# A change to a kernel

A Trainium2 kernel in raw Bass. Each change is traced through the code before it is run; then its result is given, and at the end why.

## The inputs

From the reference program:

~~~python
D_MODEL = 1024
BATCH = 1
SEQ = 256
DEPTH = 1
DEC_BATCH = 1
DEC_SEQ = 512
PAST_LEN = 128
GRID_W = 64
MIX_WIDTH = D_MODEL
NA_HEADS = 8
NA_HEAD_DIM = 64
NA_WIDTH = NA_HEADS * NA_HEAD_DIM
NA_ROWS = 8
NA_COLS = 16
RET_HEADS = 4
RET_HEAD_DIM = 128
RET_WIDTH = RET_HEADS * RET_HEAD_DIM
RET_CHUNK = 128
ROPE_BASE = 10000.0
IN_COLS = 3 * NA_WIDTH + 4 * RET_WIDTH
PEER_HEADS = 8
PEER_QDIM = 256
PEER_HALF = PEER_QDIM // 2
N_KEYS = 128
N_EXPERTS = N_KEYS * N_KEYS
PEER_TOPK = 16
PEER_BLOCK = 128
EPS = 1e-6
kernel_name = 'hymba_na_retnet_peer_encoder'
_drawn_inputs = setup_inputs
def setup_inputs(seed: int = 0) -> dict:
    key = jax.random.key(seed)
    ks = jax.random.split(key, 16)
    f32 = jnp.float32
    base = 1.0 - 2.0 ** (-5.0 - jnp.arange(RET_HEADS, dtype=f32))
    logit = jnp.log(base) - jnp.log1p(-base)
    return {
        'x_prompt': jax.random.normal(ks[0], (BATCH, SEQ, D_MODEL), f32),
        'x_sample': jax.random.normal(ks[1], (DEC_BATCH, DEC_SEQ, D_MODEL), f32),
        'norm1_g': 1.0 + 0.02 * jax.random.normal(ks[2], (DEPTH, D_MODEL), f32),
        'w_in': jax.random.normal(ks[3], (DEPTH, D_MODEL, IN_COLS), f32) * D_MODEL ** -0.5,
        'na_rpb': 0.1 * jax.random.normal(ks[4], (DEPTH, NA_HEADS, 2 * NA_ROWS - 1, 2 * NA_COLS - 1), f32),
        'ret_decay_fwd': logit[None, :] + 0.1 * jax.random.normal(ks[5], (DEPTH, RET_HEADS), f32),
        'ret_decay_bwd': logit[None, :] + 0.1 * jax.random.normal(ks[6], (DEPTH, RET_HEADS), f32),
        'ret_norm_g': 1.0 + 0.02 * jax.random.normal(ks[7], (DEPTH, RET_WIDTH), f32),
        'w_out': jax.random.normal(ks[8], (DEPTH, MIX_WIDTH, D_MODEL), f32) * MIX_WIDTH ** -0.5,
        'norm2_g': 1.0 + 0.02 * jax.random.normal(ks[9], (DEPTH, D_MODEL), f32),
        'peer_w_q': jax.random.normal(ks[10], (DEPTH, D_MODEL, PEER_HEADS * PEER_QDIM), f32) * D_MODEL ** -0.5,
        'peer_sub_keys': jax.random.normal(ks[11], (DEPTH, PEER_HEADS, 2, N_KEYS, PEER_HALF), f32) * PEER_HALF ** -0.5,
        'peer_u': jax.random.normal(ks[12], (DEPTH, N_EXPERTS, D_MODEL), f32) * D_MODEL ** -0.5,
        'peer_v': 0.5 * jax.random.normal(ks[13], (DEPTH, N_EXPERTS, D_MODEL), f32),
        'final_g': 1.0 + 0.02 * jax.random.normal(ks[14], (D_MODEL,), f32),
    }
def setup_inputs(seed=0):
    import zlib
    import numpy as np
    out = dict(_drawn_inputs(seed))
    spreads = {}
    factors = {}
    for name, (base, spread) in spreads.items():
        noise = np.random.default_rng([zlib.crc32(name.encode()), seed]).standard_normal(out[name].shape)
        drawn = base * np.exp(spread * noise) if base else spread * noise
        out[name] = __import__('jax').numpy.asarray(drawn.astype(out[name].dtype))
    for name, factor in factors.items():
        out[name] = (out[name] * factor).astype(out[name].dtype)
    return out
~~~

## The kernel

This version passes the check below. Parts that the changes do not touch are left out, as marked.

~~~python
import math
from contextlib import ExitStack
import concourse.bass as bass
import numpy as np
from concourse import mybir
F32 = mybir.dt.float32
F32R = mybir.dt.float32r
U32 = mybir.dt.uint32
ALU = mybir.AluOpType
ACT = mybir.ActivationFunctionType
AX = mybir.AxisListType
P = 128
D_MODEL = 1024
SEQ, DEC_SEQ = 256, 512
NT = (SEQ + DEC_SEQ) // P
TOK = NT * P
HALF = TOK // 2
TPH = NT // 2
KD = D_MODEL // P
GRID_W = 64
NA_HEADS, NA_DIM, NA_COLS, NA_ROWS = 8, 64, 16, 8
RET_HEADS, RET_DIM = 4, 128
WIDTH = 512
PEER_HEADS, TOPK, N_KEYS = 8, 16, 128
EPS = 1e-6
SEQS = [(0, SEQ // P), (SEQ // P, DEC_SEQ // P)]
C_NA_QK, C_NA_V, C_RET_QK, C_RET_V, C_RET_G, C_OUT, C_WQ, C_END = 0, 8, 12, 20, 24, 28, 36, 52
RING = 4
AHEAD = 3
BAND_ROWS = 14
DIFF = 896
EARLY_ROWS = [6] * NT + [4]
EARLY = sum(EARLY_ROWS)
STORES = 4
# ... lines 35 to 48 left out
def encoder_program(nc, a):
    KB = 1024
    base0 = -(-nc.sbuf_base // 32) * 32
    ctx = ExitStack()
    with ctx:
# ... lines 54 to 59 left out
        ht_hi = sb("ht_hi", 0, [P, KD, TOK], F32R)
        ht_lo = sb("ht_lo", 24 * KB, [P, KD, TOK], F32R)
        at = 48 * KB
        small = {}
        for name, cols in (("ident", 128), ("iota", 128), ("g1", KD), ("g2", KD), ("dec_f", 4), ("dec_b", 4),
                           ("lg", 8), ("lgt", 40), ("ssq", 3 * NT), ("ms", 3 * NT), ("rms", 3 * NT),
                           ("rstd", 3 * NT), ("mx", UNITS), ("nmx", UNITS), ("psum_", UNITS), ("prec", UNITS),
                           ("winmask", GRID_W)):
# ... lines 68 to 72 left out
        mix = sb("mix", A0, [P, NT, D_MODEL])
        x2 = sb("x2", A0, [P, NT, D_MODEL])
# ... lines 75 to 78 left out
        na_qk = sb("na_qk", R0, [P, 8, TOK])
        ret_v = sb("ret_v", R0, [P, NT, WIDTH])
        ret_gate = sb("ret_gate", R0 + 12 * KB, [P, NT, WIDTH])
        ret_qk = sb("ret_qk", R0 + 24 * KB, [P, 8, TOK])
        x_again = sb("x_again", R0 + 24 * KB, [P, NT, D_MODEL])
        W0 = R0 + 48 * KB
        h_tile = sb("h_tile", W0, [P, 2, D_MODEL])
# ... lines 86 to 93 left out
        dmat = sb("dmat", W0 + 16 * KB, [P, 2, DIFF])
# ... lines 95 to 104 left out
        q_t = sb("q_t", R0, [P, 16, TOK])
# ... lines 106 to 137 left out
        act_g = sb("act_g", W0 + 3 * KB, [P, 2, HALF])
        w_f = sb("w_f", W0 + 6 * KB, [P, 2, HALF])
        w_hi = sb("w_hi", W0 + 9 * KB, [P, 2, HALF], F32R)
        w_lo = sb("w_lo", W0 + 12 * KB, [P, 2, HALF], F32R)
        v_lo = sb("v_lo", W0 + 15 * KB, [P, 4, 1024], F32R)
# ... lines 143 to 160 stand in the diff
        gate_in = [S["g_in0"], S["g_in1"]]
        act_in, early_out = [S["act_in0"], S["act_in1"]], [S["early_out0"], S["early_out1"]]
        ITERS, EARLY_ITERS = N_KEYS // 4, EARLY // 4
# ... lines 164 to 171 left out
        def tile_cols(t):
            return slice(t * P, (t + 1) * P)
        def half_cols(m):
            return slice(m * HALF, (m + 1) * HALF)
        def is_token_major(c):
# ... lines 177 to 187 stand in the diff
        for h, q in ret_units:
            att_first.append(att_first[-1] + SEQS[q][1])
        block = ctx.enter_context(nc.Block())
# ... lines 191 to 207 stand in the diff
            def load_u(row, par):
                sp.dma_start(raw[:, par, :], a["experts"][row, 0]).then_inc(u_in[par], 16)
            def load_v(row, par):
                sp.dma_start(raw[:, 2 + par, :], a["experts"][row, 1]).then_inc(v_in[par], 16)
            for par in range(2):
                sp.wait_ge(S["lo_ready"], C_END - RING + par + 1)
                load_u(par, par)
            for t in range(1, NT):
                sp.wait_ge(S["s_evac"], 4 * t + 4)
# ... lines 217 to 222 stand in the diff
            load_scores(1)
            def store_gates(t, first, n, done):
                sp.dma_start(a["gates"][bass.ds(first, n), :, tile_cols(t)].rearrange("i j t -> j i t"),
                             stage[:, bass.ds(first, n)]).then_inc(done, 16)
            PART = N_KEYS // STORES
# ... lines 228 to 244 left out
                    sp.wait_ge(S["tk_first"], 4 * t + 4)
                    load_scores(t + 1)
# ... lines 247 to 252 stand in the diff
                sp.wait_ge(early_out[m], 16 * EARLY)
            def load_gates(i, e, par):
                sp.dma_start(g_in[:, par, :], a["gates"][row_of(i, e), :, half_cols(half_of(e))]
# ... lines 256 to 260 left out
            sp.wait_ge(S["g_first"], 16)
            sp.wait_ge(S["g_out"], 16 * GATE_STORES)
            for e in range(2):
                load_gates(0, e, e)
# ... lines 265 to 273 stand in the diff
                if not (end and e >= 6):
                    sp.wait_ge(S["w_ready"], i * 8 + (e + 1))
# ... lines 276 to 281 left out
                if par == 1 and not (end and not early):
                    sp.wait_ge(S["v_lo"], row + 1)
# ... lines 284 to 298 stand in the diff
            for e in range(8):
                step(EARLY_ITERS - 1, e, early=e < 6)
# ... lines 301 to 305 left out
            for t in range(NT):
                sp.wait_ge(S["y_out"], t + 1)
                sp.dma_start(a["y"][t], x2[:, t, :]).then_inc(S["late_in"], 16)
            sp.wait_ge(S["late_in"], 16 * NT)
        @block.gpsimd
        def _(pool):
            steps = Steps(pool, S["pool_step"])
            steps.add(pool.memset(s["ident"][:, :], 0.0))
            pool.iota(s["iota"][:, :], [[1, P]], base=0, channel_multiplier=0,
                      allow_small_or_imprecise_dtypes=True).then_inc(S["pool_const"], 1)
            steps.settle()
            pool.affine_select(out=s["ident"][:, :], in_=s["ident"][:, :], compare_op=ALU.not_equal, fill=1.0,
                               base=0, pattern=[[-1, P]], channel_multiplier=1).then_inc(S["pool_const"], 1)
            for dst, src in ((s["g1"], a["g1"]), (s["g2"], a["g2"]), (s["winmask"], a["winmask"])):
                pool.dma_start(dst[:, :], src).then_inc(S["const_in"], 16)
            pool.dma_start(s["dec_f"][:, :], a["dec_f"].partition_broadcast(P)).then_inc(S["const_in"], 16)
            pool.dma_start(s["dec_b"][:, :], a["dec_b"].partition_broadcast(P)).then_inc(S["const_in"], 16)
            pool.wait_ge(S["const_in"], 80)
# ... lines 324 to 333 left out
            for dst, src in ((cos, a["cos"]), (sin, a["sin"]), (diff, a["diff"]), (perm, a["perm"])):
                pool.dma_start(dst[:, :], src).then_inc(S["mid_in"], 16)
            pool.dma_start(ngain[:, :], a["ret_norm"].partition_broadcast(P)).then_inc(S["mid_in"], 16)
            pool.wait_ge(S["mid_in"], 80)
            pool.wait_ge(S["t_evac"], 32)
            for r in range(16):
                if r >= 2:
                    pool.wait_ge(S["rot_done"], r - 1)
                pool.tensor_tensor(rot_cos[:, r % 2], ret_qk[:, r // 2, half_cols(r % 2)],
                                   cos[:, half_cols(r % 2)], ALU.mult).then_inc(S["rot_c"], 1)
            for t in range(NT):
                pool.wait_ge(S["gate_silu"], t + 1)
                pool.tensor_tensor(ret_gate[:, t], ret_gate[:, t], ngain[:, :], ALU.mult
                                   ).then_inc(S["gate_ready"], 1)
            pool.wait_ge(S["src_ready"], 3 * NT)
            pool.wait_ge(S["tr_done"], 3 * NT)
            pool.dma_start(keys_t[:, :, :], a["keys"]).then_inc(S["keys_in"], 16)
            def decode(t):
                pool.wait_ge(S["tk_pos"], t + 1)
                keys = tif[:, t % 2].rearrange("p (h two) k -> p h two k", two=2)
                for k, one in enumerate((one1, one2)):
                    o4 = one[:, :, :].rearrange("p (h k) j -> p h k j", h=PEER_HEADS)
                    pool.tensor_tensor(o4, o4, keys[:, :, k, None, :].broadcast_to([P, PEER_HEADS, TOPK, TOPK]),
                                       ALU.mult).then_inc(S["one_ready"], 1)
            def hold(ready, n):
                pool.wait_ge(ready, n)
# ... lines 360 to 366 left out
            def lo(which, row, par, slot):
                hold(S[which + "_hi"], row + 1)
                hi_part, lo_part = split[which]
                pool.tensor_tensor(lo_part[:, slot], raw[:, par if which == "u" else 2 + par],
                                   hi_part[:, slot].bitcast(F32), ALU.subtract).then_inc(S[which + "_lo"], 1)
            def gated(t):
                with pool.Fori(0, P // (4 * HOT)) as i:
                    for k in range(HOT):
                        hold(S["hot_ready"], i * HOT + (32 * t + k + 1))
                        pool.tensor_tensor(hot_a[:, k], hot_a[:, k],
                                           idx_t[:, 2, t % 2, bass.ds(i * (4 * HOT) + 4 * k, 4), None
                                                 ].broadcast_to([P, 4, P]), ALU.mult).then_inc(S["hot_gated"], 1)
# ... lines 379 to 398 left out
            pool.wait_ge(S["g_first"], 16 * STORES)
# ... lines 400 to 410 left out
        def _(act):
            def hi(c):
                act.wait_ge(raw_in[c % RING], 16 * (c // RING + 1))
# ... lines 414 to 462 stand in the diff
                act.wait_ge(S["v_done"], t + 1)
                act.activation(mix[:, t, WIDTH:], ps[:, 2 + t, :], ACT.Copy).then_inc(S["v_evac"], 1)
            for n in range(UNITS + 2):
                if n < UNITS:
                    L = SEQS[seq_of(n % NT)][1] * P
# ... lines 468 to 487 left out
            for g in range(2):
                for c in range(C_RET_V + 4 * g, C_RET_G + 4 * g):
                    if c + AHEAD < C_OUT:
                        hi(c + AHEAD)
                for t in range(NT):
                    act.wait_ge(S["v_done"], NT * (g + 1) + t + 1)
                    if g == 0:
# ... lines 495 to 504 stand in the diff
                               ps[:, 6 + r % 2, 0:n * P].rearrange("p (t e) -> p t e", t=n),
# ... lines 506 to 523 stand in the diff
            def early_row(i, par, first, last):
                for m in range(2):
# ... lines 526 to 548 left out
            def hi(which, par, n, slot):
                act.wait_ge((u_in if which == "u" else v_in)[par], n)
                act.activation(split[which][0][:, slot], raw[:, par if which == "u" else 2 + par], ACT.Copy
                               ).then_inc(S[which + "_hi"], 1)
            row = 0
            for t, rows in enumerate(EARLY_ROWS):
# ... lines 555 to 566 left out
                else:
                    act.wait_ge(S["tk_diff"], t + 1)
                    act.activation(gexp[:, t % 2], gexp[:, t % 2], ACT.Exp).then_inc(S["tk_exp"], 1)
                if t >= 2:
                    act.wait_ge(S["g_out"], 16 * (STORES * (t - 1) if t < NT else GATE_STORES))
# ... lines 572 to 575 left out
            def step(i, e, early, end=False):
# ... lines 577 to 585 left out
                act.activation(w_hi[:, par], w_f[:, par], ACT.Copy).then_inc(S["w_hi_ready"], 1)
# ... lines 587 to 594 left out
            act.wait_ge(S["g_first"], 16 * STORES)
# ... lines 596 to 600 left out
            with act.Fori(EARLY_ITERS, ITERS - 1) as i:
                for e in range(8):
# ... lines 603 to 609 stand in the diff
                for k, (l, r) in enumerate(((lhs[0], rhs[0]), (lhs[0], rhs[1]), (lhs[1], rhs[0]))):
# ... lines 611 to 629 stand in the diff
                    if n >= 2:
                        pe.wait_ge(S["t_evac"], n - 1)
                for e in range(8 * part, 8 * part + 8):
# ... lines 633 to 639 stand in the diff
                g, cc, sl = v_group(c), c % 4, c % RING
                pe.wait_ge(S["lo_ready"], c + 1)
                for t in range(NT):
                    for kk in range(2):
                        k, cols = 2 * cc + kk, slice(kk * 512, kk * 512 + 512)
                        last = exact(ps[:, 2 + t, :], (ht_hi[:, k, tile_cols(t)], ht_lo[:, k, tile_cols(t)]),
                                     (sp_hi[:, sl, cols], sp_lo[:, sl, cols]), k == 0, k == KD - 1)
                    if cc == 3:
                        last.then_inc(S["v_done"], 1)
# ... lines 649 to 657 stand in the diff
            for c in range(C_NA_V, C_RET_QK):
                v_chunk(c)
            pe.wait_ge(S["t_evac"], 2 * C_NA_V)
            pe.wait_ge(S["v_evac"], NT)
            for n in range(UNITS + 2):
                if n < UNITS:
                    h, t = n // NT, n % NT
                    t0, nt = SEQS[seq_of(t)]
                    part = slice(64 * (h % 2), 64 * (h % 2) + 64)
# ... lines 667 to 671 left out
                if 1 <= n <= UNITS:
                    u = n - 1
                    nt = SEQS[seq_of(u % NT)][1]
# ... lines 675 to 681 left out
                if n >= 2:
                    u = n - 2
                    h, t = u // NT, u % NT
                    t0, nt = SEQS[seq_of(t)]
# ... lines 686 to 688 left out
                    for k in range(nt):
                        last = pe.matmul(ps[:, 6 + u % 2, 0:NA_DIM], na_pt[:, u % 2, tile_cols(k)],
                                         mix[:, t0 + k, WIDTH + h * NA_DIM:WIDTH + (h + 1) * NA_DIM],
                                         start=k == 0, stop=k == nt - 1)
                    last.then_inc(S["na_summed"], 1)
# ... lines 694 to 706 stand in the diff
                    pe.matmul(ps[:, r % 2, 0:HALF], perm[:, :], ret_qk[:, r // 2, half_cols(r % 2)],
# ... lines 708 to 722 stand in the diff
                    pe.wait_ge(S["ret_copied"], r - 1)
                for t in range(nt):
                    for k in range(nt):
                        last = pe.matmul(ps[:, 6 + r % 2, tile_cols(t)], att[:, r % 2, k, tile_cols(t)],
# ... lines 727 to 741 stand in the diff
            def turn_choice(t):
                pe.wait_ge(S["tk_chosen"], t + 1)
# ... lines 744 to 746 left out
                    last = pe.transpose(ps[:, 6, tile_cols(k)], chosen[:, k, :], s["ident"][:, :])
# ... lines 748 to 783 left out
            pe.wait_ge(S["t_evac"], 64)
# ... lines 785 to 813 left out
            def add_experts(i, e):
# ... lines 815 to 817 left out
                for t in range(TPH):
                    w = (w_hi[:, par, tile_cols(t)], w_lo[:, par, tile_cols(t)])
                    if par == 0 and positive(i * 12 + (3 * (e // 2) - 2 + t)):
                        pe.wait_ge(S["y_added"], i * 12 + (3 * (e // 2) - 2 + t))
                    for c in range(2):
                        cols = slice(c * 512, c * 512 + 512)
# ... lines 824 to 842 left out
        def _(dve):
            steps = Steps(dve, S["dve_step"])
            def lo(c):
# ... lines 846 to 857 stand in the diff
                src, col = (mix, t) if n == 0 else (x2, NT + t)
                tt = n * NT + t
                if t >= 2:
                    dve.wait_ge(S["tr_done"], tt - 1)
                dve.tensor_scalar(h_tile[:, t % 2], src[:, t, :], s["rstd"][:, col:col + 1], None, ALU.mult
                                  ).then_inc(S["src_ready"], 1)
            def turned_lo(n, t, gain):
                tt = n * NT + t
                dve.wait_ge(S["hi_evac"], tt + 1)
                bank = 2 + 2 * (tt % 2)
                for k in range(KD):
# ... lines 869 to 879 stand in the diff
                dve.wait_ge(S["const_in"], 80)
                for k, src in enumerate((s["dec_f"], s["dec_b"])):
                    steps.add(dve.tensor_copy(d[:, 4 * k:4 * k + 4], src[:, :]))
                steps.settle()
                dve.tensor_scalar(y, d, -1.0, None, ALU.mult).then_inc(S["dve_step"], 1)
# ... lines 885 to 904 left out
                steps.add(dve.tensor_tensor(acc, acc, z, ALU.mult))
                steps.add(dve.tensor_scalar(y, d, 0.0, None, ALU.min))
                steps.settle()
# ... lines 908 to 921 stand in the diff
                lo(c + AHEAD)
            for c in range(C_NA_V, C_RET_QK):
                lo(c + AHEAD)
            for n in range(UNITS + 2):
# ... lines 926 to 944 left out
                if n >= 2:
# ... lines 946 to 951 left out
                    dve.tensor_scalar(mix[:, t, h * NA_DIM:(h + 1) * NA_DIM], ps[:, 6 + u % 2, 0:NA_DIM],
                                      s["prec"][:, u:u + 1], None, ALU.mult).then_inc(S["na_out"], 1)
                if n < UNITS and n % 6 == 1:
                    lo(C_RET_QK + n // 6 + AHEAD)
            dve.wait_ge(S["mid_in"], 80)
            for c in range(C_RET_V, C_OUT):
                if c + AHEAD < C_OUT:
                    lo(c + AHEAD)
                for r in (2 * (c - C_RET_V), 2 * (c - C_RET_V) + 1):
                    dve.wait_ge(S["rot_mm"], r + 1)
                    dve.tensor_tensor(rot_sin[:, r % 2], ps[:, r % 2, 0:HALF], sin[:, half_cols(r % 2)],
                                      ALU.mult).then_inc(S["rot_s"], 1)
# ... lines 964 to 967 left out
            def decay_argument(h):
                steps.add(dve.tensor_scalar(back[:, :], diff[:, :], 0.0, s["lg"][:, 4 + h:5 + h], ALU.min, ALU.mult))
                steps.add(dve.tensor_scalar(dmat[:, h % 2], diff[:, :], 0.0, s["lg"][:, h:h + 1], ALU.max, ALU.mult))
                steps.settle()
                dve.tensor_tensor(dmat[:, h % 2], dmat[:, h % 2], back[:, :], ALU.add
# ... lines 973 to 985 stand in the diff
                for k in range(nt):
                    dve.wait_ge(S["ret_qk_done"], att_first[r] + k + 1)
                    off = 384 - k * P
# ... lines 989 to 994 stand in the diff
                last.then_inc(S["ret_stat"], 1)
            dve.wait_ge(S["ret_stat"], len(ret_units))
            for k in range(NT * RET_HEADS):
# ... lines 998 to 1000 left out
            dve.tensor_scalar(ret_rs[:, :], mv[:, :, 1], EPS, None, ALU.add).then_inc(S["ret_var"], 1)
            dve.wait_ge(S["ret_sd"], 1)
            steps.add(dve.reciprocal(ret_rs[:, :], ret_std[:, :]))
            steps.settle()
            dve.wait_ge(S["ret_copied"], len(ret_units))
            dve.wait_ge(S["gate_ready"], NT)
            for t in range(NT):
                for h in range(RET_HEADS):
                    o = mix[:, t, WIDTH + h * P:WIDTH + (h + 1) * P]
                    k = t * RET_HEADS + h
                    last = dve.tensor_scalar(o, o, mv[:, k, 0:1], ret_rs[:, k:k + 1], ALU.subtract, ALU.mult)
                steps.add(last)
# ... lines 1013 to 1033 stand in the diff
            turned_lo(2, NT - 1, s["g2"])
            for c in range(C_WQ, C_END - AHEAD):
                lo(c + AHEAD)
            def best_keys(t):
# ... lines 1038 to 1133 left out
            dve.wait_ge(S["lo_ready"], C_END)
# ... lines 1135 to 1156 left out
            def add_sums(i, e):
                if isinstance(i, int) and i == 0:
                    dve.wait_ge(x2_in[half_of(e + 7)], 16)
                for t in range(TPH):
# ... lines 1161 to 1164 left out
                    last.then_inc(S["y_added"], 1)
            def step(i, e, early):
# ... lines 1167 to 1174 left out
                dve.tensor_tensor(w_f[:, par], act_g[:, par], g_in[:, par], ALU.mult).then_inc(S["w_ready"], 1)
# ... lines 1176 to 1185 left out
            with dve.Fori(EARLY_ITERS, ITERS - 1) as i:
                for e in range(8):
                    step(i, e, False)
# ... lines 1189 to 1197 stand in the diff
def shape_constants():
    f = np.float32
# ... lines 1200 to 1225 left out
    cut = [w[:, 512 * k:512 * k + 512] for k in range(7)]
# ... lines 1227 to 1243 left out
def kernel(**inputs):
# ... lines 1245 to 1248 left out
    for name, v in laid_out(**{k: np.asarray(x) for k, x in inputs.items()}).items():
        arrays[f"in_{name}"] = v
        aps[name] = nc.dram_tensor(f"in_{name}", v.shape, mybir.dt.from_np(v.dtype), kind="ExternalInput").ap()
    aps["gates"] = nc.dram_tensor("gates", (N_KEYS, N_KEYS, TOK), F32, kind="Internal").ap()
    aps["early"] = nc.dram_tensor("early", (EARLY, 2, P, HALF), F32, kind="Internal").ap()
    aps["scores"] = nc.dram_tensor("scores", (NT, P, 16, N_KEYS), F32, kind="Internal").ap()
    aps["x2_park"] = nc.dram_tensor("x2_park", (P, NT, D_MODEL), F32, kind="Internal").ap()
    aps["y"] = nc.dram_tensor("out_y", (NT, P, D_MODEL), F32, kind="ExternalOutput").ap()
# ... lines 1257 to 1260 left out
~~~

## The check

Each version is built for the chip and then run in the instruction-level simulator with its race detector on. The run must end, and the outputs must be finite and agree with the reference within bounds. A version can fail by a data race, a semaphore race, a deadlock, NaN or inf, wrong values, a read of memory that it has not written, or a refusal by the build. The simulator fills memory that was never written with NaN and refuses most reads of bytes that still belong to an earlier tile.

## Change 1, to the kernel above

~~~diff
--- before.py
+++ after.py
@@ -143,18 +143,19 @@
         split = {"u": (u_hi, u_lo), "v": (v_hi, v_lo)}
         ps = ctx.enter_context(nc.psum_tensor("ps", [P, 8, 512], F32))
         S = {n: sem(n) for n in (
-            "pool_const", "const_in", "x_in", "mid_in", "late_in", "raw_in0", "raw_in1", "raw_in2", "raw_in3",
+            "pool_const", "const_in", "x_in0", "x_in1", "mid_in", "late_in", "raw_in0", "raw_in1", "raw_in2", "raw_in3",
             "hi_ready", "lo_ready", "v_used", "ss_done", "ms_ready", "rms_ready", "src_ready", "tr_done",
             "hi_evac", "lo_evac", "t_done", "t_evac", "v_done", "v_evac", "band_in0", "band_in1", "band_ready",
             "na_scored", "na_max", "na_exp", "na_turned", "na_copied", "na_summed", "na_out",
             "rot_mm", "rot_c", "rot_s", "rot_done", "decay_arg", "decay_ready", "ret_qk_done", "ret_att",
-            "ret_o", "ret_stat", "ret_copied", "ret_var", "ret_sd", "gate_silu", "gate_ready", "xa_in",
+            "ret_o", "na_tr", "na_hi", "na_lo", "ret_stat", "ret_copied", "ret_var", "ret_sd", "gate_silu", "gate_ready", "xa_in",
             "dve_step", "pool_step", "sc_done", "tk_first", "tk_second", "tk_diff", "tk_exp", "tk_pos",
             "one_ready", "tk_chosen", "idx_turned", "idx_ready", "x2_out", "hot_ready", "hot_gated",
             "gate_mm", "gate_evac", "g_out", "g_first", "x2_in0", "x2_in1", "s_evac", "park0", "park1", "s_in", "keys_in", "fg_in", "lg_arg", "pool_pass", "lg_exp",
             "u_in0", "u_in1", "v_in0", "v_in1", "g_in0", "g_in1", "act_in0", "act_in1", "early_out0", "early_out1", "u_hi", "u_lo", "v_hi", "v_lo",
             "a_done", "gelu_done", "w_ready", "w_hi_ready", "w_lo_ready", "y_done", "y_added", "y_out")}
         raw_in = [S[f"raw_in{i}"] for i in range(RING)]
+        x_in = [S["x_in0"], S["x_in1"]]
         band_in = [S["band_in0"], S["band_in1"]]
         park, x2_in = [S["park0"], S["park1"]], [S["x2_in0"], S["x2_in1"]]
         u_in, v_in = [S["u_in0"], S["u_in1"]], [S["v_in0"], S["v_in1"]]
@@ -177,11 +178,16 @@
             return C_NA_V <= c < C_RET_QK or C_RET_V <= c < C_WQ
         def t_index(c):
             return c if c < C_NA_V else c - 4 if c < C_RET_V else c - 20
+        def t_number(c, m):
+            k = t_index(c)
+            return 2 * k + m if k not in (0, 1, 16, 17) else 2 * (k - k % 2) + 2 * m + k % 2
+        def first_order(c):
+            return [(c, 0), (c + 1, 0), (c, 1), (c + 1, 1)]
         def v_group(c):
             return {C_NA_V: 0, C_RET_V: 1, C_RET_G: 2, C_OUT: 3, C_OUT + 4: 4}[c - c % 4]
         def used(c):
             if not is_token_major(c):
-                return S["t_done"], 2 * t_index(c) + 2
+                return S["t_done"], t_number(c, 1) + 1
             return (S["v_done"], NT * v_group(c) + NT) if c % 4 == 3 else (S["v_used"], 3 * v_group(c) + c % 4 + 1)
         ret_units = [(h, q) for h in range(RET_HEADS) for q in range(2)]
         att_first = [0]
@@ -191,17 +197,17 @@
         @block.sync
         def _(sp):
             for t in range(NT):
-                sp.dma_start(mix[:, t, :], a["x"][t]).then_inc(S["x_in"], 16)
+                sp.dma_start(mix[:, t, :], a["x"][t]).then_inc(x_in[t // TPH], 16)
             def load_chunk(c):
                 if c >= RING:
                     sp.wait_ge(S["lo_ready"], c - RING + 1)
                 sp.dma_start(raw[:, c % RING, :], a["front"][c]).then_inc(raw_in[c % RING], 16)
-            for c in range(C_OUT):
+            for c in range(C_OUT + RING):
                 load_chunk(c)
             sp.wait_ge(S["ret_o"], len(ret_units))
             for t in range(NT):
                 sp.dma_start(x_again[:, t, :], a["x"][t]).then_inc(S["xa_in"], 16)
-            for c in range(C_OUT, C_END):
+            for c in range(C_OUT + RING, C_END):
                 load_chunk(c)
             sp.wait_ge(S["src_ready"], 3 * NT)
             sp.dma_start(a["x2_park"], x2[:, :, :]).then_inc(S["x2_out"], 16)
@@ -217,6 +223,9 @@
                 sp.dma_start(a["scores"][t], sc_out[:, (t - 1) % 2]).then_inc(park[(t - 1) % 2], 16)
             for k in range(2):
                 sp.wait_ge(park[k], 16 * ((NT - k) // 2))
+            def load_x2(m):
+                tiles = slice(m * TPH, m * TPH + TPH)
+                sp.dma_start(x2[:, tiles, :], a["x2_park"][:, tiles, :]).then_inc(x2_in[m], 16)
             def load_scores(t):
                 sp.dma_start(s_cur[:, :, :], a["scores"][t]).then_inc(S["s_in"], 16)
             sp.wait_ge(S["sc_done"], 4 * NT)
@@ -247,6 +256,8 @@
             sp.wait_ge(S["tk_second"], NT)
             for par in range(2):
                 load_v(par, par)
+            sp.wait_ge(S["tk_chosen"], NT)
+            load_x2(0)
             sp.wait_ge(S["gate_evac"], 32 * NT)
             store_gates(NT - 1, 0, PART, S["g_first"])
             for m in range(2):
@@ -265,9 +276,7 @@
             for par in range(2):
                 sp.wait_ge(S["v_lo"], par + 1)
                 load_v(2 + par, par)
-            for m in range(2):
-                tiles = slice(m * TPH, m * TPH + TPH)
-                sp.dma_start(x2[:, tiles, :], a["x2_park"][:, tiles, :]).then_inc(x2_in[m], 16)
+            load_x2(1)
             def step(i, e, early, end=False):
                 r, par = e % 4 // 2, e % 2
                 row = i * 4 + (2 * (e // 4) + 2 + r)
@@ -284,15 +293,15 @@
                     load_v(row + 2, r)
             for e in range(8):
                 step(0, e, True)
-                if e in (1, 4, 7):
-                    store_gates(NT - 1, (e // 3 + 1) * PART, PART, S["g_first"])
-            sp.wait_ge(S["g_first"], 16 * STORES)
+                if e in (1, 3, 5):
+                    store_gates(NT - 1, (e + 1) // 2 * PART, PART, S["g_first"])
             with sp.Fori(1, 3) as i:
                 for e in range(8):
                     step(i, e, True)
             for par in range(2):
                 sp.wait_ge(S["u_lo"], EARLY + par + 1)
                 load_u(EARLY + 2 + par, par)
+            sp.wait_ge(S["g_first"], 16 * STORES)
             with sp.Fori(3, EARLY_ITERS - 1) as i:
                 for e in range(8):
                     step(i, e, True)
@@ -414,49 +423,48 @@
                 if c >= RING:
                     act.wait_ge(*used(c - RING))
                 act.activation(sp_hi[:, c % RING], raw[:, c % RING], ACT.Copy).then_inc(S["hi_ready"], 1)
-            def squares(n, ready):
+            def squares(n, m, ready):
                 src, scratch = (mix, junk) if n == 0 else (x2, junk) if n == 1 else (x2, junk2)
-                for t in range(NT):
+                for t in range(m * TPH, m * TPH + TPH):
                     act.wait_ge(*ready(t))
                     if n + t:
                         act.wait_ge(S["ss_done"], NT * n + t)
                     act.activation(scratch[:, :], src[:, t, :], ACT.Square,
                                    accum_out=s["ssq"][:, NT * n + t:NT * n + t + 1]).then_inc(S["ss_done"], 1)
-                act.wait_ge(S["ms_ready"], n + 1)
-                act.activation(s["rms"][:, NT * n:NT * n + NT], s["ms"][:, NT * n:NT * n + NT],
-                               ACT.Sqrt).then_inc(S["rms_ready"], 1)
-            def turned_hi(n, gain):
-                for t in range(NT):
-                    tt = n * NT + t
-                    act.wait_ge(S["tr_done"], tt + 1)
-                    if n == 1:
-                        act.wait_ge(*used(C_OUT - 1))
-                    if n == 2:
-                        act.wait_ge(*used(C_WQ - 1))
-                    bank = 2 + 2 * (tt % 2)
-                    for k in range(KD):
-                        src = ps[:, bank + k // 4, (k % 4) * P:(k % 4 + 1) * P]
-                        dst = ht_hi[:, k, tile_cols(t)]
-                        if gain is None:
-                            last = act.activation(dst, src, ACT.Copy)
-                        else:
-                            last = act.activation(dst, src, ACT.Copy, scale=gain[:, k:k + 1])
-                    last.then_inc(S["hi_evac"], 1)
+                act.wait_ge(S["ms_ready"], 2 * n + m + 1)
+                cols = slice(NT * n + m * TPH, NT * n + m * TPH + TPH)
+                act.activation(s["rms"][:, cols], s["ms"][:, cols], ACT.Sqrt).then_inc(S["rms_ready"], 1)
+            def turned_hi(n, t, gain):
+                tt = n * NT + t
+                act.wait_ge(S["tr_done"], tt + 1)
+                if n == 2:
+                    act.wait_ge(*used(C_WQ - 1))
+                for k in range(KD):
+                    src = ps[:, 2 + 2 * (tt % 2) + k // 4, tile_cols(k % 4)]
+                    last = act.activation(ht_hi[:, k, tile_cols(t)], src, ACT.Copy, scale=gain[:, k:k + 1])
+                last.then_inc(S["hi_evac"], 1)
+            def heads_hi(t, k0, ready, n, done):
+                act.wait_ge(ready, n)
+                last = act.activation(ht_hi[:, k0:k0 + 4, tile_cols(t)],
+                                      ps[:, t % 2, :].rearrange("p (k n) -> p k n", k=4), ACT.Copy)
+                last.then_inc(done, 1)
             def t_out(c, m, dst):
-                n = 2 * t_index(c) + m
+                n = t_number(c, m)
                 act.wait_ge(S["t_done"], n + 1)
-                act.activation(dst[:, half_cols(m)], ps[:, m, 0:HALF], ACT.Copy).then_inc(S["t_evac"], 1)
-            for c in range(AHEAD):
-                hi(c)
-            squares(0, lambda t: (S["x_in"], 16 * NT))
+                act.activation(dst[:, half_cols(m)], ps[:, n % 2, 0:HALF], ACT.Copy).then_inc(S["t_evac"], 1)
+            for m in range(2):
+                squares(0, m, lambda t: (x_in[t // TPH], 16 * TPH))
             act.wait_ge(S["const_in"], 80)
-            turned_hi(0, s["g1"])
+            for t in range(NT):
+                turned_hi(0, t, s["g1"])
+                if t < AHEAD:
+                    hi(t)
             act.wait_ge(S["lg_arg"], 1)
             act.activation(s["lgt"][:, 8:16], s["lgt"][:, 16:24], ACT.Exp).then_inc(S["lg_exp"], 1)
-            for c in range(C_NA_V):
-                hi(c + AHEAD)
-                for m in range(2):
-                    t_out(c, m, na_qk[:, c, :])
+            for c, m in first_order(C_NA_QK) + [(c, m) for c in range(2, C_NA_V) for m in range(2)]:
+                if (c, m) in ((0, 0), (1, 1)) or m == 0 and c >= 2:
+                    hi(c + AHEAD)
+                t_out(c, m, na_qk[:, c, :])
             for c in range(C_NA_V, C_RET_QK):
                 hi(c + AHEAD)
             for t in range(NT):
@@ -495,10 +503,17 @@
                         act.activation(ret_v[:, t], ps[:, 2 + t, :], ACT.Copy).then_inc(S["v_evac"], 1)
                     else:
                         act.activation(ret_gate[:, t], ps[:, 2 + t, :], ACT.Silu).then_inc(S["gate_silu"], 1)
+            for c in range(C_OUT, C_OUT + AHEAD):
+                hi(c)
+            def decay(h):
+                act.wait_ge(S["decay_arg"], h + 1)
+                act.activation(dmat[:, h % 2], dmat[:, h % 2], ACT.Exp).then_inc(S["decay_ready"], 1)
+            decay(0)
             for r, (h, q) in enumerate(ret_units):
-                if q == 0:
-                    act.wait_ge(S["decay_arg"], h + 1)
-                    act.activation(dmat[:, h % 2], dmat[:, h % 2], ACT.Exp).then_inc(S["decay_ready"], 1)
+                if q == 0 and h + 1 < RET_HEADS:
+                    decay(h + 1)
+                if r < NT:
+                    heads_hi(r, 0, S["na_tr"], r + 1, S["na_hi"])
                 t0, n = SEQS[q]
                 act.wait_ge(S["ret_stat"], r + 1)
                 act.activation(mix[:, t0:t0 + n, WIDTH + h * P:WIDTH + (h + 1) * P],
@@ -506,18 +521,19 @@
                                ACT.Copy).then_inc(S["ret_copied"], 1)
             act.wait_ge(S["ret_var"], 1)
             act.activation(ret_std[:, :], ret_rs[:, :], ACT.Sqrt).then_inc(S["ret_sd"], 1)
-            for c in range(C_OUT, C_OUT + AHEAD):
-                hi(c)
-            turned_hi(1, None)
-            for c in range(C_OUT, C_WQ):
+            hi(C_OUT + AHEAD)
+            for t in range(NT):
+                heads_hi(t, 4, S["tr_done"], NT + t + 1, S["hi_evac"])
+            for c in range(C_OUT + 1, C_WQ):
                 hi(c + AHEAD)
-            squares(1, lambda t: (S["v_evac"], 2 * NT + NT + t + 1))
-            turned_hi(2, s["g2"])
-            for c in range(C_WQ, C_END):
-                if c + AHEAD < C_END:
+            for m in range(2):
+                squares(1, m, lambda t: (S["v_evac"], 2 * NT + NT + t + 1))
+            for t in range(NT):
+                turned_hi(2, t, s["g2"])
+            for c, m in first_order(C_WQ) + [(c, m) for c in range(C_WQ + 2, C_END) for m in range(2)]:
+                if ((c, m) in ((C_WQ, 0), (C_WQ + 1, 1)) or m == 0 and c >= C_WQ + 2) and c + AHEAD < C_END:
                     hi(c + AHEAD)
-                for m in range(2):
-                    t_out(c, m, q_t[:, c - C_WQ, :])
+                t_out(c, m, q_t[:, c - C_WQ, :])
             def early_hi(row, par, n):
                 act.wait_ge(u_in[par], n)
                 act.activation(sp_hi[:, par], raw[:, par], ACT.Copy).then_inc(S["u_hi"], 1)
@@ -603,7 +619,8 @@
                     step(i, e, False)
             for e in range(8):
                 step(ITERS - 1, e, False, end=True)
-            squares(2, lambda t: (S["y_added"], 3 * (2 * N_KEYS // 2 - 2) + t + 1))
+            for m in range(2):
+                squares(2, m, lambda t: (S["y_added"], 3 * (2 * N_KEYS // 2 - 2) + t + 1))
         @block.tensor
         def _(pe):
             def exact(out, lhs, rhs, start, stop):
@@ -611,19 +628,31 @@
                     last = pe.matmul(out, l, r, start=start and k == 0, stop=stop and k == 2,
                                      skip_group_check=True)
                 return last
-            def turn(n, src):
-                for t in range(NT):
-                    tt = n * NT + t
-                    pe.wait_ge(S["src_ready"], tt + 1)
-                    if tt >= 2:
-                        pe.wait_ge(S["lo_evac"], tt - 1)
-                    bank = 2 + 2 * (tt % 2)
-                    for k in range(KD):
-                        last = pe.transpose(ps[:, bank + k // 4, (k % 4) * P:(k % 4 + 1) * P],
-                                            src(t)[:, k * P:(k + 1) * P], s["ident"][:, :])
-                    last.then_inc(S["tr_done"], 1)
+            def turn(n, t):
+                tt = n * NT + t
+                pe.wait_ge(S["src_ready"], tt + 1)
+                if t >= 2:
+                    pe.wait_ge(S["lo_evac"], tt - 1)
+                bank = 2 + 2 * (tt % 2)
+                for k in range(KD):
+                    last = pe.transpose(ps[:, bank + k // 4, tile_cols(k % 4)], h_tile[:, t % 2, tile_cols(k)],
+                                        s["ident"][:, :])
+                last.then_inc(S["tr_done"], 1)
+            def first_chunks(n, c):
+                for t in range(NT - 1):
+                    turn(n, t)
+                t_part(c, 0, 0)
+                t_part(c, 0, 1)
+                turn(n, NT - 1)
+                t_part(c, 0, 2)
+                for part in range(3):
+                    t_part(c + 1, 0, part)
+                pe.wait_ge(S["lo_evac"], NT * n + NT)
+                for cc in (c, c + 1):
+                    for part in range(3):
+                        t_part(cc, 1, part)
             def t_part(c, m, part):
-                n = 2 * t_index(c) + m
+                n = t_number(c, m)
                 sl = c % RING
                 if part == 0:
                     pe.wait_ge(S["lo_ready"], c + 1)
@@ -633,7 +662,7 @@
                     k, which = e // 3, e % 3
                     w = (sp_hi, sp_hi, sp_lo)[which][:, sl, k * P:(k + 1) * P]
                     x = (ht_hi, ht_lo, ht_hi)[which][:, k, half_cols(m)]
-                    last = pe.matmul(ps[:, m, 0:HALF], w, x, start=e == 0, stop=e == 23, skip_group_check=True)
+                    last = pe.matmul(ps[:, n % 2, 0:HALF], w, x, start=e == 0, stop=e == 23, skip_group_check=True)
                 if part == 2:
                     last.then_inc(S["t_done"], 1)
             def v_chunk(c):
@@ -649,9 +678,8 @@
                 if cc < 3:
                     last.then_inc(S["v_used"], 1)
             pe.wait_ge(S["pool_const"], 2)
-            turn(0, lambda t: h_tile[:, t % 2])
-            pe.wait_ge(S["lo_evac"], NT)
-            for c in range(C_NA_V):
+            first_chunks(0, C_NA_QK)
+            for c in range(C_NA_QK + 2, C_NA_V):
                 for m in range(2):
                     for part in range(3):
                         t_part(c, m, part)
@@ -694,13 +722,13 @@
                 if n < UNITS:
                     t_part(C_RET_QK + n // 6, n % 6 // 3, n % 3)
             pe.wait_ge(S["na_out"], UNITS)
-            pe.wait_ge(S["mid_in"], 80)
             for c in range(C_RET_V, C_OUT):
                 if c == C_RET_G:
                     pe.wait_ge(S["v_evac"], 2 * NT)
                 v_chunk(c)
                 for r in (2 * (c - C_RET_V), 2 * (c - C_RET_V) + 1):
                     if r == 0:
+                        pe.wait_ge(S["mid_in"], 80)
                         pe.wait_ge(S["t_evac"], 32)
                     if r >= 2:
                         pe.wait_ge(S["rot_s"], r - 1)
@@ -708,15 +736,28 @@
                               start=True, stop=True).then_inc(S["rot_mm"], 1)
             pe.wait_ge(S["rot_done"], 16)
             pe.wait_ge(S["gate_silu"], NT)
-            for r, (h, q) in enumerate(ret_units):
+            def ret_scores(r):
+                h, q = ret_units[r]
                 t0, nt = SEQS[q]
-                cols = slice(t0 * P, (t0 + nt) * P)
                 for k in range(nt):
                     n = att_first[r] + k
                     if n >= 4:
                         pe.wait_ge(S["ret_att"], n - 3)
                     pe.matmul(ps[:, 2 + n % 4, 0:nt * P], ret_qk[:, 4 + h, tile_cols(t0 + k)],
-                              ret_qk[:, h, cols], start=True, stop=True).then_inc(S["ret_qk_done"], 1)
+                              ret_qk[:, h, t0 * P:(t0 + nt) * P], start=True, stop=True
+                              ).then_inc(S["ret_qk_done"], 1)
+            ret_scores(0)
+            for r, (h, q) in enumerate(ret_units):
+                if r + 1 < len(ret_units):
+                    ret_scores(r + 1)
+                if r < NT:
+                    if r >= 2:
+                        pe.wait_ge(S["na_lo"], r - 1)
+                    for k in range(4):
+                        last = pe.transpose(ps[:, r % 2, tile_cols(k)], mix[:, r, tile_cols(k)],
+                                            s["ident"][:, :])
+                    last.then_inc(S["na_tr"], 1)
+                t0, nt = SEQS[q]
                 pe.wait_ge(S["ret_att"], att_first[r + 1])
                 if r >= 2:
                     pe.wait_ge(S["ret_stat"], r - 1)
@@ -727,15 +768,26 @@
                                          ret_v[:, t0 + k, h * P:(h + 1) * P], start=k == 0, stop=k == nt - 1,
                                          skip_group_check=True)
                 last.then_inc(S["ret_o"], 1)
-            turn(1, lambda t: mix[:, t, :])
+            pe.wait_ge(S["na_lo"], NT)
+            pe.wait_ge(S["ret_stat"], len(ret_units))
+            pe.wait_ge(S["ret_copied"], len(ret_units))
+            v_chunk(C_OUT)
+            v_chunk(C_OUT + 1)
+            for t in range(NT):
+                pe.wait_ge(S["src_ready"], NT + t + 1)
+                if t >= 2:
+                    pe.wait_ge(S["lo_evac"], NT + t - 1)
+                for k in range(4):
+                    last = pe.transpose(ps[:, t % 2, tile_cols(k)], mix[:, t, (4 + k) * P:(5 + k) * P],
+                                        s["ident"][:, :])
+                last.then_inc(S["tr_done"], 1)
             pe.wait_ge(S["lo_evac"], 2 * NT)
-            for c in range(C_OUT, C_WQ):
+            for c in range(C_OUT + 2, C_WQ):
                 if c == C_OUT + 4:
                     pe.wait_ge(S["v_evac"], 3 * NT)
                 v_chunk(c)
-            turn(2, lambda t: h_tile[:, t % 2])
-            pe.wait_ge(S["lo_evac"], 3 * NT)
-            for c in range(C_WQ, C_END):
+            first_chunks(2, C_WQ)
+            for c in range(C_WQ + 2, C_END):
                 for m in range(2):
                     for part in range(3):
                         t_part(c, m, part)
@@ -846,12 +898,12 @@
                 dve.wait_ge(S["hi_ready"], c + 1)
                 dve.tensor_tensor(sp_lo[:, c % RING], raw[:, c % RING], sp_hi[:, c % RING].bitcast(F32),
                                   ALU.subtract).then_inc(S["lo_ready"], 1)
-            def rstd(n):
-                cols = slice(NT * n, NT * n + NT)
-                dve.wait_ge(S["ss_done"], NT * (n + 1))
+            def rstd(n, m):
+                cols = slice(NT * n + m * TPH, NT * n + m * TPH + TPH)
+                dve.wait_ge(S["ss_done"], NT * n + m * TPH + TPH)
                 dve.tensor_scalar(s["ms"][:, cols], s["ssq"][:, cols], 1.0 / D_MODEL, EPS, ALU.mult, ALU.add
                                   ).then_inc(S["ms_ready"], 1)
-                dve.wait_ge(S["rms_ready"], n + 1)
+                dve.wait_ge(S["rms_ready"], 2 * n + m + 1)
                 steps.add(dve.reciprocal(s["rstd"][:, cols], s["rms"][:, cols]))
                 steps.settle()
             def normed(n, t):
@@ -869,11 +921,13 @@
                     src = ps[:, bank + k // 4, (k % 4) * P:(k % 4 + 1) * P]
                     hi_part = ht_hi[:, k, tile_cols(t)].bitcast(F32)
                     dst = ht_lo[:, k, tile_cols(t)]
-                    if gain is None:
-                        last = dve.tensor_tensor(dst, src, hi_part, ALU.subtract)
-                    else:
-                        last = dve.scalar_tensor_tensor(dst, src, gain[:, k:k + 1], hi_part, ALU.mult, ALU.subtract)
+                    last = dve.scalar_tensor_tensor(dst, src, gain[:, k:k + 1], hi_part, ALU.mult, ALU.subtract)
                 last.then_inc(S["lo_evac"], 1)
+            def heads_lo(t, k0, ready, n, done):
+                dve.wait_ge(ready, n)
+                dve.tensor_tensor(ht_lo[:, k0:k0 + 4, tile_cols(t)],
+                                  ps[:, t % 2, :].rearrange("p (k n) -> p k n", k=4),
+                                  ht_hi[:, k0:k0 + 4, tile_cols(t)].bitcast(F32), ALU.subtract).then_inc(done, 1)
             def log_decays():
                 lg, w = s["lg"], s["lgt"]
                 d, y, z, z2, acc = (w[:, 8 * k:8 * k + 8] for k in range(5))
@@ -908,14 +962,15 @@
                 steps.add(dve.tensor_tensor(lg[:, :], y, acc, ALU.subtract))
                 steps.settle()
                 steps.add(dve.tensor_scalar(lg[:, 4:8], lg[:, 4:8], -1.0, None, ALU.mult))
-            for c in range(AHEAD):
-                lo(c)
-            rstd(0)
             dve.wait_ge(S["const_in"], 80)
             for t in range(NT):
+                if t % TPH == 0:
+                    rstd(0, t // TPH)
                 normed(0, t)
                 if t:
                     turned_lo(0, t - 1, s["g1"])
+                if 1 <= t <= AHEAD:
+                    lo(t - 1)
             turned_lo(0, NT - 1, s["g1"])
             log_decays()
             for c in range(C_NA_V):
@@ -973,13 +1028,13 @@
                                   ).then_inc(S["decay_arg"], 1)
             dve.wait_ge(S["rot_done"], 16)
             dve.wait_ge(S["na_exp"], UNITS)
+            for c in range(C_OUT, C_OUT + AHEAD):
+                lo(c)
             decay_argument(0)
-            for r, (h, q) in enumerate(ret_units):
-                t0, nt = SEQS[q]
+            def decayed(r):
+                h, q = ret_units[r]
+                nt = SEQS[q][1]
                 L = nt * P
-                if q == 0 and h + 1 < RET_HEADS:
-                    dve.wait_ge(S["decay_arg"], h + 1)
-                    decay_argument(h + 1)
                 if r >= 2:
                     dve.wait_ge(S["ret_o"], r - 1)
                 dve.wait_ge(S["decay_ready"], h + 1)
@@ -989,6 +1044,16 @@
                     dve.scalar_tensor_tensor(att[:, r % 2, k, 0:L], ps[:, 2 + (att_first[r] + k) % 4, 0:L],
                                              RET_DIM ** -0.5, dmat[:, h % 2, off:off + L], ALU.mult, ALU.mult
                                              ).then_inc(S["ret_att"], 1)
+            decayed(0)
+            for r, (h, q) in enumerate(ret_units):
+                t0, nt = SEQS[q]
+                if q == 0 and h + 1 < RET_HEADS:
+                    dve.wait_ge(S["decay_arg"], h + 1)
+                    decay_argument(h + 1)
+                if r + 1 < len(ret_units):
+                    decayed(r + 1)
+                if r < NT:
+                    heads_lo(r, 0, S["na_hi"], r + 1, S["na_lo"])
                 dve.wait_ge(S["ret_o"], r + 1)
                 for t in range(nt):
                     last = dve.bn_stats(stats[:, (t0 + t) * RET_HEADS + h, :], ps[:, 6 + r % 2, tile_cols(t)])
@@ -1013,21 +1078,21 @@
                 steps.settle()
                 dve.tensor_tensor(mix[:, t, WIDTH:], mix[:, t, WIDTH:], ret_gate[:, t], ALU.mult
                                   ).then_inc(S["src_ready"], 1)
-            for c in range(C_OUT, C_OUT + AHEAD):
-                lo(c)
-            for t in range(NT):
-                turned_lo(1, t, None)
+            lo(C_OUT + AHEAD)
+            for t in range(NT):
+                heads_lo(t, 4, S["hi_evac"], NT + t + 1, S["lo_evac"])
             dve.wait_ge(S["xa_in"], 16 * NT)
             for half in range(2):
-                for c in range(C_OUT + 4 * half, C_OUT + 4 * half + 4):
+                for c in range(C_OUT + 4 * half + (half == 0), C_OUT + 4 * half + 4):
                     lo(c + AHEAD)
                 cols = slice(half * 512, half * 512 + 512)
                 for t in range(NT):
                     dve.wait_ge(S["v_done"], NT * (3 + half) + t + 1)
                     dve.tensor_tensor(x2[:, t, cols], ps[:, 2 + t, :], x_again[:, t, cols], ALU.add
                                       ).then_inc(S["v_evac"], 1)
-            rstd(1)
-            for t in range(NT):
+            for t in range(NT):
+                if t % TPH == 0:
+                    rstd(1, t // TPH)
                 normed(1, t)
                 if t:
                     turned_lo(2, t - 1, s["g2"])
@@ -1189,9 +1254,10 @@
             for e in range(8):
                 step(ITERS - 1, e, False)
             add_sums(ITERS - 1, 8)
-            rstd(2)
             dve.wait_ge(S["fg_in"], 16)
             for t in range(NT):
+                if t % TPH == 0:
+                    rstd(2, t // TPH)
                 col = 2 * NT + t
                 dve.scalar_tensor_tensor(x2[:, t, :], x2[:, t, :], s["rstd"][:, col:col + 1], fgain[:, :],
                                          ALU.mult, ALU.mult).then_inc(S["y_out"], 1)
~~~

### Trace

1. The diff, hunk by hunk.
 - Semaphores: `x_in` becomes `x_in0`/`x_in1`; `na_tr`, `na_hi`, `na_lo` are new.
 - `t_number` and `first_order` renumber the half products of chunk pairs at t_index 0,1 and 16,17; `used` follows.
 - sync: split x loads; four `C_OUT` chunks load before `x_again`; `load_x2` is split; the `g_first` stores and wait move.
 - ACT: `squares(n, m, ...)` handles three tiles a call; `turned_hi` is per tile; new `heads_hi`, `decay`; the `hi` calls move.
 - PE: `turn` per tile, `first_chunks`, bank `n % 2`, `ret_scores` one unit ahead, head transposes into banks 0 and 1, `v_chunk(C_OUT)` and the next one early.
 - DVE: `rstd(n, m)` per three tiles inside the `normed` loops, `heads_lo`, `decayed` one unit ahead, the `lo` calls moved.

2. Semaphores and x loads. sync increments `x_in[t // TPH]` with TPH = 3, so each reaches 48. ACT waits `(x_in[t // TPH], 16 * TPH)` = 48, the full count of its own semaphore. The Trainium skill, under DMA, says only the full count of 16 per transfer means all data landed; three transfers on one semaphore with a wait for all three meets that.

3. `t_number`. Indices 0 and 1 give (0,0)=0, (1,0)=1, (0,1)=2, (1,1)=3; indices 16 and 17 give 32, 33, 34, 35. Every other index gives 2k+m. `first_chunks` issues in that order and `first_order` evacuates in that order, in bank `n % 2`. `used(0)` becomes `t_done` 3 and `used(1)` becomes 4, the counts after the second halves. The numbers agree.

4. `first_chunks(0, 0)` on PE. `t_part(0, 0, 0)` reads the columns of tiles 0 to 2. It follows `turn(0, 4)`, which waits `lo_evac` 3, so those tiles are written. The second halves wait for `lo_evac` 6. The reads close, provided that DVE and ACT get as far as these counts.

5. The start of ACT. Its new order is:
 `for m in range(2): squares(0, m, lambda t: (x_in[t // TPH], 16 * TPH))`, then the `const_in` wait, then `for t in range(NT): turned_hi(0, t, s["g1"])`.
 Call `squares(0, 0)`: tiles 0, 1, 2 raise `ss_done` to 3; `act.wait_ge(S["ms_ready"], 2 * n + m + 1)` waits for 1; Sqrt raises `rms_ready` to 1.
 Call `squares(0, 1)`: tiles 3, 4, 5 raise `ss_done` to 6; the wait is now `ms_ready` 2. No `turned_hi` has been issued at that point.

6. The start of DVE, over the same span. After `const_in` 80:
 t = 0: `rstd(0, 0)` waits `ss_done` 3, raises `ms_ready` to 1, waits `rms_ready` 1, settles. `normed(0, 0)` raises `src_ready` to 1.
 t = 1: 1 % 3 is not 0, so no `rstd`. `normed(0, 1)` raises `src_ready` to 2. Then `turned_lo(0, 0, s["g1"])` begins with `dve.wait_ge(S["hi_evac"], tt + 1)`, that is `hi_evac` 1.
 t = 3 would be the trip with `rstd(0, 1)`, the one that raises `ms_ready` to 2.

7. Question: can anything raise `hi_evac` to 1 while ACT stands at `ms_ready` 2? The printed incrementers of `hi_evac` are `last.then_inc(S["hi_evac"], 1)` in `turned_hi` and the `heads_hi(t, 4, ..., S["hi_evac"])` calls. Both are on ACT, after `squares(0, 1)`. Can anything else raise `ms_ready`? The printed incrementer is the `tensor_scalar` in `rstd`, on DVE, whose second call lies behind the `hi_evac` wait. So ACT waits for DVE's trip t = 3, and DVE, in trip t = 1, waits for ACT's `turned_hi(0, 0)`. Each engine has its own in-order instruction stream (the Trainium skill's big-picture page: own sequencer, own program counter), so neither passes its wait.

8. Does DMA or PE speed alter this? No. PE executes `turn(0, 0)` and `turn(0, 1)`, raising `tr_done` to 2, and then `turn(0, 2)` waits `src_ready` 3, which DVE does not give. Pool's constants and the x loads all complete and release nothing further. The values at rest are `ss_done` 6, `ms_ready` 1, `rms_ready` 1, `src_ready` 2, `tr_done` 2, `hi_evac` 0. Before the change `rstd(0)` stood ahead of the `normed` loop and raised `ms_ready` with no `hi_evac` wait before it; that ordering is gone.

9. The same shape recurs for n = 1: ACT runs both `squares(1, m)` calls before any `turned_hi(2, t)`, while DVE calls `turned_lo(2, 0)` at t = 1, before `rstd(1, 1)` at t = 3. That would stop as well, if reached. For n = 2 the last DVE loop has only `rstd` and the `y_out` products, so `rstd(2, 1)` is reached and no cycle arises.

10. The retention pipeline, briefly. `ret_scores(1)` issues n = 2..5 and waits `ret_att` 1 and 2 at n = 4 and 5, which `decayed(0)` supplies. `decay(1)` waits `decay_arg` 2, issued by DVE at r = 0. At r = 2 the head transposes wait `na_lo` 1, given by `heads_lo(0)` in DVE trip 0. No cycle shows here. `dmat` slot reuse at r = 2h is preceded by the `ret_o` 2h wait of trip r - 1, which implies unit 2h-1's `ret_att`.

11. The early output chunks. Chunks 28 and 29 use k = 0..3, exactly what `heads_hi`/`heads_lo` with k0 = 0 fill, behind `na_lo` 6. The second head transposes go to banks 0 and 1 while the accumulators stand in banks 2 to 7, so no accumulating bank is cleared. Whether `sp_hi` for chunks 28 to 30 overlaps `att` is on left-out lines and stays open; it lies after the stop.

12. `turn(2, 1)` writes banks 4 and 5 without a `lo_evac` wait. `src_ready` 14 comes from a DVE instruction after the add that read bank 5, and VectorE is strict FIFO per the Trainium skill's PSUM page. This is not an earlier failure.

13. Weighing: the wait cycle between `ms_ready` 2 and `hi_evac` 1 is met in the first normalization, on every schedule, before any matmul. No race, wrong value or unwritten read shows ahead of it, and no operand there is newly illegal. The forecast is a hang at the start.

Verdict before the run: it deadlocks (chance of passing: 2 in 100).

### Result

The version deadlocked.

~~~text
DeadlockException: Deadlock detected!
simulate(): machine quiescent with 18 timeline(s) still parked — deadlock:
  core 0 I-10498: parked on SemWait { wait: SyncWait { sync_type: semaphore, id: 118, ant_name: Some("hi_evac"), wait_mode: sem_ge_imm, wait_value: Some(1), wait_reg: None }, receive_overhead_ns: 7 }
  core 0 I-1376: parked on SemWait { wait: SyncWait { sync_type: semaphore, id: 128, ant_name: Some("na_max"), wait_mode: sem_ge_imm, wait_value: Some(6), wait_reg: None }, receive_overhead_ns: 8 }
  core 0 I-149: parked on SemWait { wait: SyncWait { sync_type: semaphore, id: 111, ant_name: Some("lo_ready"), wait_mode: sem_ge_imm, wait_value: Some(1), wait_reg: None }, receive_overhead_ns: 0 }
[cut]
~~~

## Trying a fix

Steps 5 to 7 found it: the parked hi_evac wait of 1 is DVE's in `turned_lo(0, 0, s["g1"])`, and lo_ready 1 is sync's in `load_chunk(4)`. The message is cut. With ACT's order as it stands, a repair must raise ms_ready to 2 before that wait; step 9's twin needs 4.

~~~diff
--- before.py
+++ after.py
@@ -965,6 +965,6 @@
             dve.wait_ge(S["const_in"], 80)
             for t in range(NT):
-                if t % TPH == 0:
-                    rstd(0, t // TPH)
+                if t < 2:
+                    rstd(0, t)
                 normed(0, t)
                 if t:
@@ -1092,6 +1092,6 @@
                                       ).then_inc(S["v_evac"], 1)
             for t in range(NT):
-                if t % TPH == 0:
-                    rstd(1, t // TPH)
+                if t < 2:
+                    rstd(1, t)
                 normed(1, t)
                 if t:
~~~

At t = 1 DVE now raises ms_ready to 2, or 4 for n = 1, before its first hi_evac wait, so ACT reaches `turned_hi`. Tile 3 is normalized after both halves are ready, and `normed` 0 still overlaps the second squares. Open risks are left-out addresses: `junk` against `h_tile`, `sp_hi` against `att`, and the early x2 load. The counts of the later pipelines agree, so a pass is more likely than not. Chance of passing: 77 in 100.

The patched version passed the check.

The pass confirms that the simulator meets neither wait cycle; nothing ran on a chip, and no run tested a hunk alone. The patch cures the fault, but `normed(n, 1)` now waits until the second half's squares are done, more order than `turned_lo` needs.

One correction. For n = 1 the wait in `turned_lo(2, 0, s["g2"])` is not DVE's first on `hi_evac`: `heads_lo(t, 4, S["hi_evac"], NT + t + 1, S["lo_evac"])` waits earlier.

## Why change 1 failed

The rule comes from the code and the Trainium skill's big-picture page: each engine runs its own instruction stream and synchronizes with the others only through semaphores, so when each of two engines waits for an increment that only the other gives, and gives it only after its own wait, neither wait ends. Before the change a single `rstd(0)`, and later `rstd(1)`, stood ahead of its `normed` loop, with no `turned_lo` of that pass before it. A chip would hang too (not run).

The trace in hindsight. The forecast was right. Steps 5 to 7 decided it. Recounted, `ss_done` 6, `src_ready` 2, `tr_done` 2 and `hi_evac` 0 follow from the code; the message confirms the `hi_evac` wait only.

Step 9's second cycle is real in the code, and the patched version removes it with the second hunk. Step 11's open doubt, whether `sp_hi` overlaps `att`, rested on left-out lines; the patched version's simulator pass found no fault there but settles nothing about a chip.

Step 12 leaned on VectorE's FIFO order for bank 5. In the failing version `ss_done` 9 covers `v_evac` only to 21, and bank 5's add is 22. In the patched version `rstd(1, 1)` stands before `normed(1, 1)`, so `src_ready` 14 follows `ss_done` 12, which covers `v_evac` to 24.

To carry over. When a reduction handshake is split into halves and one half moves into a loop, compare both engines' full wait order: here every `ms_ready` that ACT needs before its first `turned_hi` of a pass must be raised before DVE's first `turned_lo` wait on `hi_evac` in that pass.
